# A change to a kernel

A Trainium2 kernel in raw Bass for eight cores. Each change is traced through the code before it is run; then its result is given, and at the end why.

## The inputs

From the reference program:

~~~python
D_MODEL = 4096
BATCH = 1
SEQ = 256
DEPTH = 2
CHUNK = 64
N_META = 16
EPS = 1e-6
NEG_INF = -1e30
A_HEADS = 32
A_KV_HEADS = 4
HEAD_DIM = 64
A_WIDTH = A_HEADS * HEAD_DIM
KV_WIDTH = A_KV_HEADS * HEAD_DIM
WINDOW = 128
WINDOW_CHUNKS = WINDOW // CHUNK
POOL_WINDOWS = (2, 4, 8, 16)
B_GROUPS = len(POOL_WINDOWS)
B_WIDTH = D_MODEL - A_WIDTH
B_GROUP_WIDTH = B_WIDTH // B_GROUPS
C_WIDTH = D_MODEL
CONV_WIDTH = 31
REL_BUCKETS = 32
REL_MAX_DIST = 128
N_EVEN = (DEPTH + 1) // 2
N_ODD = DEPTH // 2
AB_IN = A_WIDTH + 2 * KV_WIDTH + A_WIDTH + B_WIDTH + B_WIDTH
AB_SPLITS = (A_WIDTH, A_WIDTH + KV_WIDTH, A_WIDTH + 2 * KV_WIDTH,
             2 * A_WIDTH + 2 * KV_WIDTH, 2 * A_WIDTH + 2 * KV_WIDTH + B_WIDTH)
C_IN = 3 * C_WIDTH
kernel_name = "hybrid_swa_pool_conformer_trunk"
_drawn_inputs = setup_inputs
def setup_inputs(seed: int = 0) -> dict:
    key = jax.random.key(seed)
    ks = jax.random.split(key, 20)
    f32 = jnp.float32
    nrm = lambda k, shape, s: jax.random.normal(k, shape, f32) * s
    return {
        "x": nrm(ks[0], (BATCH, SEQ, D_MODEL), 1.0),
        "meta_tokens": nrm(ks[1], (N_META, D_MODEL), 1.0),
        "norm_g": 1.0 + nrm(ks[2], (DEPTH, D_MODEL), 0.02),
        "final_norm_g": 1.0 + nrm(ks[3], (D_MODEL,), 0.02),
        "rel_bias": nrm(ks[4], (REL_BUCKETS, A_HEADS), 0.5),
        "w_in_ab": nrm(ks[5], (N_EVEN, D_MODEL, AB_IN), D_MODEL ** -0.5),
        "attn_sinks": nrm(ks[6], (N_EVEN, A_HEADS), 0.5),
        "w_pool": nrm(ks[7], (N_EVEN, B_GROUPS, B_GROUP_WIDTH, B_GROUP_WIDTH), B_GROUP_WIDTH ** -0.5),
        "pool_scale": 1.0 + nrm(ks[8], (N_EVEN, B_WIDTH), 0.05),
        "w_out_ab": nrm(ks[9], (N_EVEN, A_WIDTH + B_WIDTH, D_MODEL), (A_WIDTH + B_WIDTH) ** -0.5),
        "w_in_c": nrm(ks[10], (N_ODD, D_MODEL, C_IN), D_MODEL ** -0.5),
        "dw_w": nrm(ks[11], (N_ODD, CONV_WIDTH, C_WIDTH), CONV_WIDTH ** -0.5),
        "dw_b": nrm(ks[12], (N_ODD, C_WIDTH), 0.02),
        "ln_g": 1.0 + nrm(ks[13], (N_ODD, C_WIDTH), 0.02),
        "ln_b": nrm(ks[14], (N_ODD, C_WIDTH), 0.02),
        "w_out_c": nrm(ks[15], (N_ODD, C_WIDTH, D_MODEL), C_WIDTH ** -0.5),
    }
def setup_inputs(seed=0):
    import zlib
    import numpy as np
    out = dict(_drawn_inputs(seed))
    spreads = {}
    factors = {'norm_g': 3.877,
     'final_norm_g': 8.048,
     'attn_sinks': 64.0,
     'pool_scale': 3.112,
     'dw_b': 4.754,
     'ln_g': 38.569,
     'ln_b': 37.122}
    for name, (base, spread) in spreads.items():
        noise = np.random.default_rng([zlib.crc32(name.encode()), seed]).standard_normal(out[name].shape)
        drawn = base * np.exp(spread * noise) if base else spread * noise
        out[name] = __import__('jax').numpy.asarray(drawn.astype(out[name].dtype))
    for name, factor in factors.items():
        out[name] = (out[name] * factor).astype(out[name].dtype)
    return out
~~~

## The kernel

This version passes the check below. Parts that the changes do not touch are left out, as marked.

~~~python
from contextlib import ExitStack
import math
import numpy as np
import concourse.bass as bass
from concourse import mybir
F32 = mybir.dt.float32
ALU = mybir.AluOpType
ACT = mybir.ActivationFunctionType
AX = mybir.AxisListType
P = 128
D = 4096
KB = D // P
META, SEQ, CHUNK = 16, 256, 64
HEADS, KV, HD = 32, 4, 64
SCALE = HD ** -0.5
TAPS = 31
POOL_W = (2, 4, 8, 16)
EPS = 1e-6
NEG = -1e30
# ... lines 20 to 26 stand in the diff
LEAD = 16
BAND = 3 * CHUNK
KEYS = BAND + META
OWN_AT = BAND - OWN
HN0 = OWN_AT - LEAD
HN = LEAD + OWN
SUMS = KEYS + GROUPS + 2
ROUNDS = 2 * GROUPS
HEADS_R = 4
PAIRS = 5
MORE = 3
ROW = 2
CH = 2048
STRIP = 512
STRIPS = CH // STRIP
UNITS = {"q": (1, 32), "kv": (1, 8), "ga": (1, 32), "gb": (1, 32), "u": (1, 32), "pool": (1, 4), "out0": (2, 32),
         "vg": (4, 32), "gc": (2, 32), "out1": (2, 32)}
STAGES = (("q", 0), ("ga", 0), ("gb", 0), ("u", 0), ("out0", 0), ("out0", 1), ("gc", 0),
          ("vg", 0), ("vg", 1), ("vg", 2), ("vg", 3), ("gc", 1), ("out1", 0), ("out1", 1))
# ... lines 46 to 51 stand in the diff
for _n, _k in (("g0", KB), ("mask", GROUPS * KEYS), ("inv", len(POOL_W) * OWN), ("sink", 2 * HEADS_R), ("g1", KB),
               ("lng", KB), ("lnb", KB), ("dwb", KB), ("pscale", KB // 2), ("dww", KB * TAPS)):
    COLS[_n] = NCOL
    NCOL += _k
EARLY = COLS["mask"]
MATS = ("ident", "same")
def streamed():
    order = []
    for name, k in STAGES:
        for j in range(NCH[name]):
            order.append((name, k, j))
            if (name, k, j) in KV_AFTER:
                order.append(("kv", 0, KV_AFTER[name, k, j]))
            if (name, k, j) == POOL_AFTER:
                order.extend(("pool", 0, i) for i in range(NCH["pool"]))
    return order
PLACE = {chunk: c for c, chunk in enumerate(streamed())}
def place(name, k, j):
    return PLACE[name, k, j]
def end(name, k):
    return place(name, k, NCH[name] - 1) + 1
def transfers():
    out, c = [], 0
    while c < CHUNKS:
        n = 1 if c < 2 or c >= CHUNKS - 2 else ROW
        out.append((c, n))
        c += n
    return out
def slots():
    free = [0] * PAIRS + [end("gb", 0)] * 2 + [end("u", 0)]
    slot, after = {}, {}
    for c in range(0, CHUNKS, ROW):
        pair = free.index(min(free))
        after[c] = free[pair]
        free[pair] = c + ROW
# ... lines 87 to 91 left out
for _c, _n in transfers():
    _count[SLOT[_c]] += 16
    LANDED.update({_c + _i: (SLOT[_c], _count[SLOT[_c]]) for _i in range(_n)})
def build(nc, works_in, wstream, xt, cols_in, bias_in, rows_in, mats_in, gf_in, out):
    with ExitStack() as ctx:
        def sb(name, shape):
            return ctx.enter_context(nc.sbuf_tensor(name, shape, F32))
        def sem(name):
            return ctx.enter_context(nc.semaphore(name))
        raw = sb("raw", [P, ROW * PAIRS, CH])
        cols = sb("cols", [P, NCOL])
        mats = sb("mats", [P, len(MATS), P])
        ones = sb("ones", [P, P])
        own_store = sb("own", [P, KB * HN])
        hown = own_store[:, :].rearrange("p (k t) -> p k t", k=KB)
        h1T = own_store[:, 0:KB * OWN].rearrange("p (k t) -> p k t", k=KB)
        small = sb("small", [P, 7, HEADS_R])
        mx, nm, sd, es, sm, tot, rec = (small[:, i, :] for i in range(7))
        rcol = sb("rstd_columns", [P, GROUPS + 2])
        root1 = sb("root1", [P, 3, GROUPS])
        root2 = sb("root2", [P, 3, NEW])
        root3 = sb("root3", [P, 3, 2])
        ssq = sb("ssq", [P, 2, GROUPS])
        ssum = sb("ssum", [P, GROUPS])
        ss2 = sb("ss2", [P, 2, 2])
        warm = sb("warm", [P, 1])
        zero = sb("zero", [P, 1])
        mu = sb("mu", [P, NEW])
        def carver(store, size):
            at = 0
            def carve(n, start=None):
                nonlocal at
                at = (at if start is None else start) + n
                assert at <= size
                return store[:, at - n:at]
            return carve
# ... lines 128 to 134 stand in the diff
        gf = work(2 * STRIP).rearrange("p (n c) -> p n c", n=2)
        d = work(GROUPS * STRIP).rearrange("p (g c) -> p g c", g=GROUPS)
        dT = work(GROUPS * STRIP).rearrange("p (g b c) -> p g b c", g=GROUPS, b=4)
        prod_store = work(NEW * TAPS, 4 * 2 * STRIP)
        prod = prod_store.rearrange("p (t s) -> p t s", t=NEW)
        ycT = work(KB * NEW).rearrange("p (k t) -> p k t", k=KB)
        more_w = work(ROW * CH, 4 * 2 * STRIP + 2 * CH)
        attn = carver(sb("attn", [P, 13696]), 13696)
        bias = attn(ROUNDS * HEADS_R * KEYS, 0).rearrange("p (e k) -> p e k", k=KEYS)
        q = attn(GROUPS * STRIP).rearrange("p (g c) -> p g c", g=GROUPS)
        ya = q
        qT = attn(GROUPS * STRIP).rearrange("p (g b c) -> p g b c", g=GROUPS, b=4)
        kT = attn(KV * KEYS).rearrange("p (s k) -> p s k", s=KV)
        v = attn(2 * KV * HD).rearrange("p (n c) -> p n c", n=2)
        lg_store = attn(HEADS_R * KEYS)
# ... lines 150 to 156 stand in the diff
        yb = attn(GROUPS * STRIP).rearrange("p (g c) -> p g c", g=GROUPS)
        more_a = [attn(ROW * CH) for _ in range(2)]
        junk = attn(STRIP)
        part = attn(4 * NEW).rearrange("p (i t) -> p i t", i=4)
        uT = attn(8 * OWN, 0).rearrange("p (k t) -> p k t", k=8)
        sg = attn(GROUPS * STRIP // 2).rearrange("p (g c) -> p g c", g=GROUPS)
        sgc = attn(2 * STRIP).rearrange("p (g c) -> p g c", g=2)
        y_store = attn(KB * NEW)
        y = y_store.rearrange("p (k t) -> p k t", k=KB)
        o = y_store.rearrange("p (n g c) -> p n g c", n=2, g=2)
        sqc = [half.rearrange("p (k t) -> p k t", k=KB // 2)
               for half in (prod_store[:, 0:KB // 2 * NEW], attn(KB // 2 * NEW, 0))]
# ... lines 169 to 173 left out
        def block_of(c, at, n):
            i = CH * (SLOT[c] % ROW) + at
            return pair_of_slots(c)[:, i:i + n]
        ps = ctx.enter_context(nc.psum_tensor("ps", [P, 8, STRIP], F32))
        def col(name, i=0, n=1):
            return cols[:, COLS[name] + i:COLS[name] + i + n]
        def mat(name):
            return mats[:, MATS.index(name), :]
        def blocks(name, k0, n, t):
# ... lines 183 to 189 stand in the diff
        bias_in_s = sem("bias_loaded")
        h_in = sem("residual_loaded")
        gf_in_s = sem("final_gain_loaded")
        ones_set = sem("ones_set")
        bias_ready = sem("bias_masked")
        sq_ready = sem("squares_ready")
        sq_added = sem("squares_added")
        xg_ready = sem("input_gained")
        sq_total = sem("squares_totalled")
        sq_summed = sem("squares_summed")
        var_ready = sem("var_ready")
        root_ready = sem("root_ready")
        rstd0_ready = sem("rstd0_ready")
        hn_ready = sem("own_normalised")
        pooled = sem("pooled")
        q_copied = sem("q_copied")
# ... lines 206 to 211 stand in the diff
        nm_ready = sem("neg_max_ready")
        sd_ready = sem("sink_diff_ready")
        exp_done = sem("exp_done")
        p_turned = sem("probs_turned")
        pt_ready = sem("probs_t_ready")
# ... lines 217 to 237 left out
        ln_mean_mm = sem("ln_mean_summed")
        parts_added = sem("ln_parts_added")
        centred = sem("ln_centred")
        squares_added = sem("ln_squares_added")
        ln_squared = sem("ln_squared")
        ln_var_mm = sem("ln_var_summed")
# ... lines 244 to 252 left out
        out_ready = [sem(f"out_ready{n}") for n in range(2)]
        out_done = sem("out_stored")
        dve_step = sem("dve_step")
        held = sem("held")
        block = ctx.enter_context(nc.Block())
# ... lines 258 to 278 stand in the diff
                sp.wait_ge(out_done, 64)
        @block.gpsimd
        def _(pool):
            with pool.If(pool.value_load(works_in, min_val=0, max_val=1) == 1):
                nc.gpsimd.memset(ones[:, :], 1.0).then_inc(ones_set, 1)
                nc.gpsimd.memset(zero[:, :], 0.0).then_inc(ones_set, 1)
                nc.gpsimd.memset(sq_all[:, KEYS:], 1.0).then_inc(ones_set, 1)
                pool.wait_ge(bias_in_s, 16)
                pool.wait_ge(cols_in_s, 16)
                for g in range(GROUPS):
                    rows = bias[:, 8 * g:8 * g + 8, :]
                    nc.gpsimd.tensor_tensor(rows, rows,
                                            col("mask", KEYS * g, KEYS).unsqueeze(1).broadcast_to([P, 8, KEYS]),
                                            ALU.add).then_inc(bias_ready, 1)
        @block.tensor
        def _(pe):
            with pe.If(pe.value_load(works_in, min_val=0, max_val=1) == 1):
# ... lines 296 to 302 stand in the diff
                            task()
                        if j == 0:
                            for s, n in free:
                                pe.wait_ge(s, n)
                            if onto is not None:
                                for i, g in enumerate(groups):
                                    nc.tensor.matmul(ps[:, bank + i, :], mat("ident"), onto(g), start=True, stop=False)
                        if j in ready:
                            pe.wait_ge(*ready[j])
# ... lines 312 to 317 stand in the diff
                                                      start=j == 0 and onto is None, stop=j == NCH[name] - 1)
                        mm.then_inc(chunks_used, 1)
                def own_x(kb, s, g):
                    return xT[:, kb, OWN_AT + TG * g:OWN_AT + TG * g + TG]
                def own(kb, s, g):
                    return hown[:, kb, LEAD + TG * g:LEAD + TG * g + TG]
# ... lines 324 to 366 stand in the diff
                            pe.wait_ge(s, n)
                        for b in range(4):
                            tr = nc.tensor.transpose(ps[:, bank, P * b:P * b + P], src[:, P * b:P * b + P],
                                                     mat("ident"))
                        tr.then_inc(done, 1)
                    return task
                def scores(r):
                    def task():
                        if r:
# ... lines 376 to 381 stand in the diff
                                for s in range(STRIPS):
                                    mm = nc.tensor.matmul(ps[TG * s:TG * s + TG, 6 + par, KEYS * b:KEYS * b + KEYS],
                                                          qT[rows, r // 2, 2 * (r % 2) + b, TG * s:TG * s + TG],
                                                          kT[rows, s, :], start=True, stop=True)
                        mm.then_inc(s_done, 1)
                    return task
                def probs_turn(r):
                    def task():
                        pe.wait_ge(exp_done, r + 1)
                        for e in range(HEADS_R):
                            nc.tensor.transpose(ps[:, 6, P * e:P * e + P], lg[:, e, 0:P], mat("ident"))
                            tr = nc.tensor.transpose(ps[0:KEYS - P, 7, P * e:P * e + P], lg[:, e, P:KEYS],
                                                     mat("ident"))
                        tr.then_inc(p_turned, 1)
                    return task
                def weighted_values(r):
                    def task():
                        pe.wait_ge(pt_ready, r + 1)
                        for e in range(HEADS_R):
                            par, b = e // 2, e % 2
                            for s in range(STRIPS):
                                out_ = ps[TG * s:TG * s + TG, 6, HD * (2 * b + par):HD * (2 * b + par) + HD]
                                lhs = slice(P * e + TG * s, P * e + TG * s + TG)
                                kv = slice(HD * s, HD * s + HD)
                                nc.tensor.matmul(out_, pt[:, 0, lhs], v[:, 0, kv], start=True, stop=False)
                                mm = nc.tensor.matmul(out_, pt[0:KEYS - P, 1, lhs], v[0:KEYS - P, 1, kv],
                                                      start=False, stop=True)
                        mm.then_inc(pv_done, 1)
                    return task
                def pool_products():
                    pe.wait_ge(dT_ready, GROUPS)
                    for j in range(NCH["pool"]):
                        c = place("pool", 0, j)
                        landed(c)
                        for g in range(GROUPS):
                            for s in range(STRIPS):
                                mm = nc.tensor.matmul(ps[TG * s:TG * s + TG, 3 + g, :], dT[:, g, j, TG * s:TG * s + TG],
                                                      block_of(c, STRIP * s, STRIP),
                                                      start=j == 0, stop=j == NCH["pool"] - 1)
                        mm.then_inc(chunks_used, 1)
                def hidden_sums():
                    pe.wait_ge(h_squared, 2 * GROUPS)
                    for n in range(2):
                        mm = nc.tensor.matmul(ps[:, 6, 0:GROUPS], mat("same"), ssq[:, n, :], start=n == 0, stop=n == 1)
                    mm.then_inc(rms1_mm, 1)
                def token_sums(parts, bank, done, *waits):
                    def task():
                        for s, n in waits:
                            pe.wait_ge(s, n)
                        for i, src in enumerate(parts):
                            mm = nc.tensor.matmul(ps[:, bank, 0:NEW], ones[:, :], src, start=i == 0,
                                                  stop=i == len(parts) - 1)
# ... lines 434 to 454 stand in the diff
                     ready={0: (yaT_ready, 3), 16: (ybT_ready, 3)}, hooks={
                    2: [turn(6, d[:, 0, :], d_turned, (d_copied, 1))],
                    3: [turn(7, d[:, 1, :], d_turned, (d_copied, 2))],
                    5: [turn(6, d[:, 2, :], d_turned, (d_copied, 3), (dT_ready, 1))],
                    8: [pool_products]})
                unit("out0", 1, 3, lambda kb, s, g: yT[:, kb, TG * g:TG * g + TG], every, free=((yb_ready, 3),))
                def h1(kb, s, g):
                    return h1T[:, kb, TG * g:TG * g + TG]
                unit("gc", 0, 0, h1, every[1:], free=((h_ready, 3),), ready={0: (h1T_ready, 3), 16: (h1T_ready, 6)},
                     hooks={16: [hidden_sums]})
                unit("vg", 0, 3, h1, every, free=((h_ready, 6),))
                unit("vg", 1, 0, h1, every, free=((gate_c, 2),))
# ... lines 467 to 474 stand in the diff
                unit("out1", 0, 0, yc, every[1:], free=((u_ready, 12),), onto=lambda g: h[:, g, 0, :],
                     ready={0: (yc_ready, 1), 16: (yc_ready, 2)})
                def first_sums():
                    pe.wait_ge(h2_squared, 2)
                    pe.wait_ge(centred, 1)
                    nc.tensor.matmul(ps[:, 7, 0:2], mat("same"), ss2[:, 0, :], start=True, stop=False)
                unit("out1", 1, 3, yc, every[1:], free=((gate_c, 4),), onto=lambda g: h[:, g, 1, :],
                     hooks={6: [first_sums]})
                pe.wait_ge(h2_squared, 4)
                nc.tensor.matmul(ps[:, 7, 0:2], mat("same"), ss2[:, 1, :], start=False, stop=True).then_inc(rms2_mm, 1)
        @block.vector
        def _(dve):
            works = dve.value_load(works_in, min_val=0, max_val=1)
            with dve.If(works == 0):
                idle = raw[0:1, :, :]
                nc.vector.memset(idle, 0.0).then_inc(held, 1)
                for i in range(HOLD):
                    dve.wait_ge(held, i + 1)
                    nc.vector.tensor_tensor(idle, idle, idle, ALU.mult).then_inc(held, 1)
                dve.wait_ge(held, HOLD + 1)
            with dve.If(works == 1):
                steps = 0
                def after(ins):
                    nonlocal steps
                    steps += 1
                    ins.then_inc(dve_step, 1)
                    return steps
                def variance(src, r):
                    nc.vector.tensor_scalar(r[:, 0, :], src, 1.0 / D, EPS, ALU.mult, ALU.add).then_inc(var_ready, 1)
# ... lines 504 to 513 left out
                def pool_tokens(k0):
                    src = hown[:, k0:k0 + 4, :]
                    a, w = src, 1
                    for f in range(4):
# ... lines 518 to 527 left out
                        ins = nc.vector.tensor_tensor(dst, dst, src[:, :, LEAD:], ALU.subtract)
                    ins.then_inc(pooled, 1)
                def softmax_max(r):
# ... lines 531 to 534 left out
                    nc.vector.scalar_tensor_tensor(
                        lg.rearrange("p (a b) k -> p a (b k)", a=2), ps[:, 6:8, 0:2 * KEYS], SCALE,
                        bias[:, HEADS_R * r:HEADS_R * r + HEADS_R, :].rearrange("p (a b) k -> p a (b k)", a=2),
                        ALU.mult, ALU.add).then_inc(s_out, 1)
                    dve.wait_ge(s_out, r + 1)
                    i = after(nc.vector.tensor_reduce(mx, lg, AX.X, ALU.max))
# ... lines 541 to 543 left out
                    nc.vector.tensor_scalar(nm, mx, -1.0, None, ALU.mult).then_inc(nm_ready, 1)
# ... lines 545 to 551 left out
                def attention_out(r, i):
                    dve.wait_ge(pv_done, r + 1)
                    dve.wait_ge(dve_step, i)
                    at = 256 * (r % 2)
                    nc.vector.tensor_tensor(
                        ya[:, r // 2, at:at + 256].rearrange("p (b a c) -> p b a c", b=2, a=2),
                        ps[:, 6, 0:256].rearrange("p (b a c) -> p b a c", b=2, a=2),
                        rec.rearrange("p (a b) -> p b a", a=2).unsqueeze(3).broadcast_to([P, 2, 2, HD]),
                        ALU.mult).then_inc(ya_out, 1)
                def group(x, k0, g, n=16):
                    return x[:, k0:k0 + n, TG * g:TG * g + TG]
# ... lines 563 to 584 stand in the diff
                                            ALU.mult).then_inc(hn_ready, 1)
                dve.wait_ge(chunks_used, end("kv", 0))
                for kv in range(KV):
                    rows = slice(64 * (kv % 2), 64 * (kv % 2) + 64)
                    at = KEYS * (kv // 2)
                    for half in range(2):
                        ins = nc.vector.tensor_tensor(kT[64 * half:64 * half + 64, kv, :], ps[rows, 6, at:at + KEYS],
                                                      root0[rows, 2, 0:KEYS], ALU.mult)
                ins.then_inc(kT_ready, 1)
                dve.wait_ge(cols_in_s, 16)
                dve.wait_ge(hn_ready, 4)
                for i in range(2):
                    pool_tokens(4 * i)
                dve.wait_ge(kT_ready, 1)
                for r in range(ROUNDS):
                    dve.wait_ge(bias_ready, r // 2 + 1)
# ... lines 601 to 603 left out
                for g in range(GROUPS):
                    dve.wait_ge(gate_a, g + 1)
                    dve.wait_ge(ya_out, ROUNDS)
                    nc.vector.tensor_tensor(ya[:, g, :], ya[:, g, :], sga[:, g, :], ALU.mult).then_inc(ya_ready, 1)
# ... lines 608 to 610 left out
                dve.wait_ge(chunks_used, end("pool", 0))
                for g in range(GROUPS):
                    dve.wait_ge(gate_b, g + 1)
                    nc.vector.tensor_tensor(yb[:, g, :], ps[:, 3 + g, :], yb[:, g, :], ALU.mult).then_inc(yb_ready, 1)
# ... lines 615 to 622 left out
                def hidden(n):
                    dve.wait_ge(chunks_used, end("out0", n))
# ... lines 625 to 627 left out
                def hidden_t(n):
# ... lines 629 to 632 left out
                    for g in range(GROUPS):
                        dve.wait_ge(dve_step, i - GROUPS + 1 + g)
                        nc.vector.tensor_tensor(group(h1T, 16 * n, g), group(h1T, 16 * n, g),
                                                blocks("g1", 16 * n, 16, TG), ALU.mult).then_inc(h1T_ready, 1)
# ... lines 637 to 646 left out
                def glu(i):
                    bank = 3 - 3 * (i % 2)
                    for g in range(GROUPS):
                        dve.wait_ge(sig_done, GROUPS * i + g + 1)
                        nc.vector.scalar_tensor_tensor(sg[:, g, :], ps[:, bank + g, 0:STRIP // 2], root1[:, 2, g:g + 1],
                                                       sg[:, g, :], ALU.mult, ALU.mult).then_inc(u_ready, 1)
# ... lines 653 to 659 left out
                def convolve(i):
                    dve.wait_ge(uT_ready, GROUPS * (i + 1))
                    for f in range(8):
                        k0 = 8 * i + f
                        first = uT[:, f, OWN - NEW - TAPS + 1:OWN]
# ... lines 665 to 672 left out
                    nc.vector.tensor_tensor(yn, yn, blocks("dwb", 8 * i, 8, NEW), ALU.add).then_inc(conv_done, 1)
                    dve.wait_ge(conv_done, i + 1)
                    nc.vector.tensor_reduce(part[:, i, :], by_token(yn), AX.X, ALU.add).then_inc(parts_added, 1)
# ... lines 676 to 685 left out
                dve.wait_ge(ln_mean_mm, 1)
# ... lines 687 to 689 left out
                for n in range(2):
                    dve.wait_ge(ln_squared, n + 1)
                    nc.vector.tensor_reduce(part[:, n, :], by_token(sqc[n]), AX.X, ALU.add)\
                        .then_inc(squares_added, 1)
                dve.wait_ge(ln_var_mm, 1)
# ... lines 695 to 701 left out
                nc.vector.tensor_tensor(y, y, blocks("lnb", 0, KB, NEW), ALU.add).then_inc(ln_scaled, 1)
                dve.wait_ge(ln_silu, 1)
                for n in range(2):
# ... lines 705 to 707 left out
                    k = slice(16 * n, 16 * n + 16)
                    nc.vector.tensor_tensor(ycT[:, k, :], ycT[:, k, :], y[:, k, :], ALU.mult).then_inc(yc_ready, 1)
                dve.wait_ge(gf_in_s, 16)
                for n in range(2):
                    for g in range(2):
                        dve.wait_ge(h2_squared, 2 * n + g + 1)
                        nc.vector.tensor_tensor(o[:, n, g, :], ps[:, 3 * n + g, :], gf[:, n, :], ALU.mult)\
                            .then_inc(h2_gained, 1)
                dve.wait_ge(rms2_mm, 1)
                variance(ps[:, 7, 0:2], root3)
                inverse_root(4, root3).then_inc(rstd2_ready, 1)
                dve.wait_ge(rstd2_ready, 1)
                for g in range(2):
                    nc.vector.tensor_scalar(o[:, 0, g, :], o[:, 0, g, :], root3[:, 2, g:g + 1], None, ALU.mult)\
                        .then_inc(out_ready[0], 1)
        @block.scalar
        def _(act):
            with act.If(act.value_load(works_in, min_val=0, max_val=1) == 1):
                def copy(dst, src, done):
                    nc.scalar.activation(dst, src, ACT.Copy).then_inc(done, 1)
                def root(k, r):
# ... lines 729 to 756 stand in the diff
                        nc.scalar.activation(lg[:, e, :], lg[:, e, :], ACT.Exp, bias=nm[:, e:e + 1],
                                             accum_out=sm[:, e:e + 1])
                    act.wait_ge(sd_ready, r + 1)
                    nc.scalar.activation(es, sd, ACT.Exp).then_inc(exp_done, 1)
                def probs_t(r):
                    act.wait_ge(p_turned, r + 1)
                    nc.scalar.activation(pt[0:KEYS - P, 1, :], ps[0:KEYS - P, 7, :], ACT.Copy)
                    copy(pt[:, 0, :], ps[:, 6, :], pt_ready)
# ... lines 765 to 767 left out
                act.wait_ge(chunks_used, end("ga", 0))
                for g in range(GROUPS):
                    nc.scalar.activation(sga[:, g, :], ps[:, 3 + g, :], ACT.Silu).then_inc(gate_a, 1)
# ... lines 771 to 773 left out
                act.wait_ge(chunks_used, end("gb", 0))
                for g in range(GROUPS):
                    nc.scalar.activation(yb[:, g, :], ps[:, g, :], ACT.Silu).then_inc(gate_b, 1)
                act.wait_ge(chunks_used, end("u", 0))
                act.dma_start(h.rearrange("p g n c -> p (g n c)"), rows_in).then_inc(h_in, 16)
                act.dma_start(gf.rearrange("p n c -> p (n c)"), gf_in).then_inc(gf_in_s, 16)
                for g in range(GROUPS):
                    copy(d[:, g, :], ps[:, 3 + g, :], d_copied)
# ... lines 782 to 795 left out
                def gate(i):
                    act.wait_ge(chunks_used, end("vg", i))
                    if i:
                        act.wait_ge(uT_ready, GROUPS * i)
                    bank = 3 - 3 * (i % 2)
# ... lines 801 to 803 left out
                def gate_silu(n):
                    act.wait_ge(chunks_used, end("gc", n))
# ... lines 806 to 814 left out
                for n in range(2):
                    k = slice(16 * n, 16 * n + 16)
                    nc.scalar.activation(sqc[n], y[:, k, :], ACT.Square).then_inc(ln_squared, 1)
# ... lines 818 to 821 left out
                for n in range(2):
# ... lines 823 to 825 left out
                    act.wait_ge(chunks_used, end("out1", n))
# ... lines 827 to 856 left out
def kernel(**inputs):
# ... lines 858 to 863 left out
    turn = np.arange(D).reshape(2, STRIPS, KB // 2, TG).swapaxes(1, 2).reshape(D)
    glu = w_c[:, 0:2 * D].reshape(D, 2, 2, STRIPS, 2, STRIP // 2).transpose(0, 2, 4, 3, 1, 5).reshape(D, 2 * D)
    kv = w_ab[:, 2048:2560].reshape(8, 4, P, STRIP).transpose(0, 2, 1, 3).reshape(8, P, CH)
# ... lines 867 to 880 left out
    mats = np.stack([np.eye(P), t[:, None] == t[None]], 1).astype(np.float32)
# ... lines 882 to 884 left out
    for core in range(CORES):
        keys, queries, mask, bucket, inv = worker_tables(core // 2)
        xt = tokens[far + keys].T.reshape(KB, P, KEYS).transpose(1, 0, 2)
        rows = tokens[far + queries].reshape(GROUPS, TG, 2, STRIPS, STRIP).transpose(3, 1, 0, 2, 4).reshape(P, -1)
        bias = a["rel_bias"][bucket][:, :, heads].reshape(GROUPS, TG, KEYS, 4, 8).transpose(3, 1, 0, 4, 2)
        cols = np.concatenate([chan(a["norm_g"][0]), strips(mask).reshape(P, -1),
# ... lines 891 to 908 left out
~~~

## The check

Each version is built for the chip and then run in the instruction-level simulator with its race detector on. The run must end, and the outputs must be finite and agree with the reference within bounds. A version can fail by a data race, a semaphore race, a deadlock, NaN or inf, wrong values, a read of memory that it has not written, or a refusal by the build. The simulator fills memory that was never written with NaN and refuses most reads of bytes that still belong to an earlier tile.

## Change 1, to the kernel above

~~~diff
--- before.py
+++ after.py
@@ -20,7 +20,7 @@
 CORES = 8
 WORKERS = CORES // 2
 NEW = SEQ // WORKERS
-HOLD = 51
+HOLD = 53
 TG = 32
 GROUPS = 3
 OWN = GROUPS * TG
@@ -46,6 +46,8 @@
 NCH = {name: n for name, (_, n) in UNITS.items()}
 CHUNKS = sum(k * n for k, n in UNITS.values())
 POOL_AFTER = ("out0", 0, 7)
+X_PARTS = ((0, 1), (1, 3)) + tuple((4 * g, 4) for g in range(1, 8))
+X_BEFORE = {0: (0,), 1: (1,), 2: (2,), **{5 * g - 3 - (5 * g - 3) % 2: (g + 1,) for g in range(2, 8)}}
 KV_AFTER = {("q", 0, 4 * j + 3): j for j in range(UNITS["kv"][1])}
 COLS = {}
 NCOL = 0
@@ -128,7 +130,7 @@
         work = carver(sb("work", [P, 4 * KB * OWN]), 4 * KB * OWN)
         xT = work(KB * KEYS, 0).rearrange("p (k t) -> p k t", k=KB)
         sq = work(2 * 4 * KEYS).rearrange("p (s k t) -> p s k t", s=2, k=4)
-        sq_sum = work(8 * KEYS).rearrange("p (g t) -> p g t", g=8)
+        sq_sum = work(len(X_PARTS) * KEYS).rearrange("p (g t) -> p g t", g=len(X_PARTS))
         sq_all = work(2 * P)
         hp = work(4 * KB * OWN, 0).rearrange("p (f k t) -> p f k t", f=4, k=KB)
         h = work(GROUPS * 2 * STRIP, 0).rearrange("p (g n c) -> p g n c", g=GROUPS, n=2)
@@ -150,7 +152,9 @@
         lg = lg_store.rearrange("p (e k) -> p e k", e=HEADS_R)
         root0 = lg_store[:, 0:3 * SUMS].rearrange("p (i k) -> p i k", i=3)
         pt = attn(2 * STRIP).rearrange("p (n c) -> p n c", n=2)
-        sga = attn(GROUPS * STRIP).rearrange("p (g c) -> p g c", g=GROUPS)
+        sga_store = attn(GROUPS * STRIP)
+        sga = sga_store.rearrange("p (g c) -> p g c", g=GROUPS)
+        vT = sga_store[:, 0:2 * KEYS].rearrange("p (b k) -> p b k", b=2)
         pa = attn(4 * HN).rearrange("p (k t) -> p k t", k=4)
         pb = attn(4 * HN).rearrange("p (k t) -> p k t", k=4)
         yT = attn(KB * OWN, 0).rearrange("p (k t) -> p k t", k=KB)
@@ -183,7 +187,7 @@
             return col(name, k0, n).unsqueeze(2).broadcast_to([P, n, t])
         raw_full = [sem(f"raw_full{s}") for s in range(ROW * (PAIRS + MORE))]
         chunks_used = sem("chunks_used")
-        x_loaded = [sem(f"x_loaded{g}") for g in range(8)]
+        x_loaded = [sem(f"x_loaded{g}") for g in range(len(X_PARTS))]
         gain_in = sem("gain_loaded")
         cols_in_s = sem("columns_loaded")
         mats_in_s = sem("matrices_loaded")
@@ -206,6 +210,8 @@
         q_turned = sem("q_turned")
         qT_ready = sem("qT_ready")
         kT_ready = sem("kT_ready")
+        vT_copied = sem("values_copied")
+        v_turned = sem("values_turned")
         v_ready = sem("v_ready")
         s_done = sem("scores_done")
         s_out = sem("scores_out")
@@ -258,21 +264,16 @@
         @block.sync
         def _(sp):
             with sp.If(sp.value_load(works_in, min_val=0, max_val=1) == 1):
-                def x_load(g):
-                    sp.dma_start(xT[:, 4 * g:4 * g + 4, :], xt[:, 4 * g:4 * g + 4, :]).then_inc(x_loaded[g], 16)
-                x_load(0)
-                for i, (c, n) in enumerate(transfers()):
+                for c, n in transfers():
+                    for part_ in X_BEFORE.get(c, ()):
+                        k0, kn = X_PARTS[part_]
+                        sp.dma_start(xT[:, k0:k0 + kn, :], xt[:, k0:k0 + kn, :]).then_inc(x_loaded[part_], 16)
                     if USED_BEFORE.get(c):
                         if SLOT[c] >= ROW * PAIRS:
                             sp.wait_ge(yaT_ready, GROUPS)
                         sp.wait_ge(chunks_used, USED_BEFORE[c])
                     sp.dma_start(block_of(c, 0, n * CH), wstream[:, c:c + n, :].rearrange("p n w -> p (n w)"))\
                         .then_inc(raw_full[SLOT[c]], 16)
-                    if i < 5:
-                        x_load(i + 1)
-                    if i == 4:
-                        x_load(6)
-                        x_load(7)
                 for g in range(2):
                     sp.wait_ge(out_ready[0], g + 1)
                     sp.dma_start(out[:, 0, g, :], o[:, 0, g, :]).then_inc(out_done, 16)
@@ -296,7 +297,7 @@
                 def landed(c):
                     slot, count = LANDED[c]
                     pe.wait_ge(raw_full[slot], count)
-                def unit(name, k, bank, stationary, groups, free=(), hooks=(), ready=(), onto=None):
+                def unit(name, k, bank, stationary, groups, free=(), late=(), hooks=(), ready=(), onto=None):
                     hooks, ready = dict(hooks), dict(ready)
                     for j in range(NCH[name]):
                         for task in hooks.get(j, ()):
@@ -312,6 +313,8 @@
                         c = place(name, k, j)
                         landed(c)
                         for i, g in enumerate(groups):
+                            if j == 0 and i in late:
+                                pe.wait_ge(*late[i])
                             for s in range(STRIPS):
                                 mm = nc.tensor.matmul(ps[TG * s:TG * s + TG, bank + i, :], stationary(j, s, g),
                                                       block_of(c, STRIP * s, STRIP),
@@ -324,43 +327,35 @@
                 def input_sums():
                     pe.wait_ge(ones_set, 3)
                     pe.wait_ge(sq_total, 1)
-                    nc.tensor.matmul(ps[:, 5, 0:KEYS], ones[:, :], sq_all[:, 0:KEYS], start=True, stop=True)
+                    nc.tensor.matmul(ps[:, 3, 0:KEYS], ones[:, :], sq_all[:, 0:KEYS], start=True, stop=True)
                     for g in range(GROUPS):
                         for s in range(STRIPS):
                             at = OWN_AT + TG * g
-                            nc.tensor.matmul(ps[TG * s:TG * s + TG, 5, KEYS + g:KEYS + g + 1], sq_all[:, at:at + TG],
+                            nc.tensor.matmul(ps[TG * s:TG * s + TG, 3, KEYS + g:KEYS + g + 1], sq_all[:, at:at + TG],
                                              ones[:, 0:1], start=True, stop=True)
                     for i in range(2):
                         at = KEYS + GROUPS + i
-                        mm = nc.tensor.matmul(ps[:, 5, at:at + 1], sq_all[:, P * i:P * i + P], ones[:, 0:1],
+                        mm = nc.tensor.matmul(ps[:, 3, at:at + 1], sq_all[:, P * i:P * i + P], ones[:, 0:1],
                                               start=True, stop=True)
                     mm.then_inc(sq_summed, 1)
-                def nothing(bank, first):
-                    return nc.tensor.matmul(ps[:, bank, :], ones[:, :], zero[:, :].broadcast_to([P, STRIP]),
-                                            start=first, stop=not first)
                 def keys_values(j):
                     def task():
-                        if j == 0:
-                            pe.wait_ge(ones_set, 3)
-                            nothing(6, True)
-                            nothing(7, True)
                         c = place("kv", 0, j)
                         landed(c)
-                        for kk in range(4):
-                            kb = 4 * j + kk
-                            w = block_of(c, STRIP * kk, STRIP)
-                            for b in range(2):
-                                nc.tensor.matmul(ps[:, 6, KEYS * b:KEYS * b + KEYS], w[:, P * b:P * b + P],
-                                                 xT[:, kb, :], start=False, stop=False)
-                            nc.tensor.matmul(ps[:, 7, 0:KV * HD], xT[:, kb, 0:P], w[:, KV * HD:],
-                                             start=False, stop=False)
-                            mm = nc.tensor.matmul(ps[0:KEYS - P, 7, KV * HD:], xT[:, kb, P:KEYS], w[:, KV * HD:],
-                                                  start=False, stop=False)
-                        if j == NCH["kv"] - 1:
-                            nothing(6, False)
-                            mm = nothing(7, False)
+                        for kb in range(4 * j, 4 * j + 4):
+                            for b, bank in enumerate((6, 7, 4, 5)):
+                                mm = nc.tensor.matmul(ps[:, bank, 0:KEYS], block_of(c, STRIP * (kb % 4) + P * b, P),
+                                                      xT[:, kb, :], start=kb == 0, stop=kb == KB - 1)
                         mm.then_inc(chunks_used, 1)
                     return task
+                def values_turn():
+                    pe.wait_ge(vT_copied, 2)
+                    pe.wait_ge(qT_ready, 2)
+                    for b in range(2):
+                        nc.tensor.transpose(ps[:, 7, P * b:P * b + P], vT[:, b, 0:P], mat("ident"))
+                        tr = nc.tensor.transpose(ps[0:KEYS - P, 7, KV * HD + P * b:KV * HD + P * b + P],
+                                                 vT[:, b, P:KEYS], mat("ident"))
+                    tr.then_inc(v_turned, 1)
                 def turn(bank, src, done, *waits):
                     def task():
                         for s, n in waits:
@@ -376,6 +371,7 @@
                             pe.wait_ge(ya_out, r)
                         else:
                             pe.wait_ge(qT_ready, GROUPS)
+                            pe.wait_ge(v_ready, 1)
                         for par in range(2):
                             rows = slice(64 * par, 64 * par + 64)
                             for b in range(2):
@@ -434,21 +430,22 @@
                         mm.then_inc(done, 1)
                     return task
                 every = tuple(range(GROUPS))
-                unit("q", 0, 0, own_x, every, ready={4 * g: (xg_ready, g + 1) for g in range(8)},
-                     hooks={**{4 * g + 4: [keys_values(g)] for g in range(7)}, 14: [input_sums]})
+                unit("q", 0, 0, own_x, every, ready={k0: (xg_ready, g + 1) for g, (k0, _) in enumerate(X_PARTS)},
+                     hooks={**{4 * g + 4: [keys_values(g)] for g in range(7)}, 30: [input_sums]})
                 keys_values(7)()
                 pe.wait_ge(mats_in_s, 16)
-                unit("ga", 0, 3, own, every, free=((var_ready, 1),), ready={0: (hn_ready, 4)}, hooks={
+                unit("ga", 0, 3, own, every, free=((var_ready, 1),), late={1: (vT_copied, 1), 2: (vT_copied, 2)}, ready={0: (hn_ready, 4)}, hooks={
                     2: [turn(6, q[:, 0, :], q_turned, (q_copied, 1), (kT_ready, 1))],
-                    3: [turn(7, q[:, 1, :], q_turned, (q_copied, 2), (v_ready, 1))],
+                    3: [turn(7, q[:, 1, :], q_turned, (q_copied, 2))],
+                    5: [values_turn],
                     6: [turn(6, q[:, 2, :], q_turned, (q_copied, 3), (qT_ready, 1))],
                     9: [scores(0)], 12: [probs_turn(0)], 14: [weighted_values(0)],
                     16: [scores(1)], 19: [probs_turn(1)], 21: [weighted_values(1)],
                     23: [scores(2)], 26: [probs_turn(2)], 28: [weighted_values(2)], 30: [scores(3)]})
                 unit("gb", 0, 0, own, every, free=((q_copied, 3),), hooks={
-                    1: [probs_turn(3)], 3: [weighted_values(3)],
-                    5: [scores(4)], 8: [probs_turn(4)], 10: [weighted_values(4)],
-                    12: [scores(5)], 15: [probs_turn(5)], 17: [weighted_values(5)]})
+                    2: [probs_turn(3)], 4: [weighted_values(3)],
+                    6: [scores(4)], 9: [probs_turn(4)], 11: [weighted_values(4)],
+                    13: [scores(5)], 16: [probs_turn(5)], 18: [weighted_values(5)]})
                 unit("u", 0, 3, lambda kb, s, g: hp[:, s, kb, TG * g:TG * g + TG], every, free=((gate_a, 3),),
                      ready={0: (pooled, 8)})
                 unit("out0", 0, 0, lambda kb, s, g: yT[:, kb, TG * g:TG * g + TG], every, free=((gate_b, 3),),
@@ -467,8 +464,8 @@
                 unit("vg", 2, 3, h1, every, free=((u_ready, 3),))
                 unit("vg", 3, 0, h1, every, free=((u_ready, 6),))
                 unit("gc", 1, 3, h1, every[1:], free=((u_ready, 9),), hooks={
-                    19: [token_sums([part[:, i, :] for i in range(4)], 7, ln_mean_mm, (parts_added, 4))],
-                    23: [token_sums([part[:, i, :] for i in range(2)], 6, ln_var_mm, (squares_added, 2),
+                    22: [token_sums([part[:, i, :] for i in range(4)], 7, ln_mean_mm, (parts_added, 4))],
+                    25: [token_sums([part[:, i, :] for i in range(2)], 6, ln_var_mm, (squares_added, 2),
                                     (rms1_out, 1))]})
                 def yc(kb, s, g):
                     return ycT[:, kb, TG * (g - 1):TG * g]
@@ -563,22 +560,22 @@
                 def turned(dst, src):
                     return nc.vector.transpose(dst, src.rearrange("p (b c) -> p b c", c=TG))
                 dve.wait_ge(gain_in, 16)
-                for g in range(8):
+                for g, (k0, n) in enumerate(X_PARTS):
                     dve.wait_ge(sq_ready, g + 1)
-                    k = slice(4 * g, 4 * g + 4)
-                    nc.vector.tensor_tensor(xT[:, k, :], xT[:, k, :], blocks("g0", 4 * g, 4, KEYS), ALU.mult)\
+                    k = slice(k0, k0 + n)
+                    nc.vector.tensor_tensor(xT[:, k, :], xT[:, k, :], blocks("g0", k0, n, KEYS), ALU.mult)\
                         .then_inc(xg_ready, 1)
-                    nc.vector.tensor_reduce(sq_sum[:, g, :], sq[:, g % 2, :, :].rearrange("p k t -> p t k"), AX.X,
+                    nc.vector.tensor_reduce(sq_sum[:, g, :], sq[:, g % 2, 0:n, :].rearrange("p k t -> p t k"), AX.X,
                                             ALU.add).then_inc(sq_added, 1)
-                dve.wait_ge(sq_added, 8)
+                dve.wait_ge(sq_added, len(X_PARTS))
                 nc.vector.tensor_reduce(sq_all[:, 0:KEYS], sq_sum.rearrange("p g t -> p t g"), AX.X, ALU.add)\
                     .then_inc(sq_total, 1)
                 dve.wait_ge(sq_summed, 1)
-                variance(ps[:, 5, 0:SUMS], root0)
+                variance(ps[:, 3, 0:SUMS], root0)
                 i = after(inverse_root(1, root0))
                 dve.wait_ge(dve_step, i)
                 nc.vector.tensor_copy(rcol[:, :], root0[:, 2, KEYS:SUMS]).then_inc(rstd0_ready, 1)
-                dve.wait_ge(xg_ready, 8)
+                dve.wait_ge(xg_ready, len(X_PARTS))
                 for i in range(4):
                     nc.vector.tensor_tensor(hown[:, 8 * i:8 * i + 8, :], xT[:, 8 * i:8 * i + 8, HN0:HN0 + HN],
                                             root0[:, 2, HN0:HN0 + HN].unsqueeze(1).broadcast_to([P, 8, HN]),
@@ -729,28 +726,32 @@
                     act.wait_ge(var_ready, k)
                     nc.scalar.activation(r[:, 2, :], r[:, 0, :], ACT.Sqrt).then_inc(root_ready, 1)
                 act.dma_start(cols[:, 0:EARLY], cols_in[:, 0:EARLY]).then_inc(gain_in, 16)
-                for g in range(8):
+                for g, (k0, n) in enumerate(X_PARTS):
                     act.wait_ge(x_loaded[g], 16)
                     if g >= 2:
                         act.wait_ge(sq_added, g - 1)
-                    nc.scalar.activation(sq[:, g % 2, :, :], xT[:, 4 * g:4 * g + 4, :], ACT.Square)\
-                        .then_inc(sq_ready, 1)
-                act.wait_ge(chunks_used, place("q", 0, 12))
-                act.dma_start(mats[:, :, :], mats_in).then_inc(mats_in_s, 16)
-                act.dma_start(cols[:, EARLY:], cols_in[:, EARLY:]).then_inc(cols_in_s, 16)
-                act.dma_start(bias, bias_in).then_inc(bias_in_s, 16)
+                    nc.scalar.activation(sq[:, g % 2, 0:n, :], xT[:, k0:k0 + n, :], ACT.Square).then_inc(sq_ready, 1)
+                    if g == 6:
+                        act.dma_start(mats[:, :, :], mats_in).then_inc(mats_in_s, 16)
+                        act.dma_start(cols[:, EARLY:], cols_in[:, EARLY:]).then_inc(cols_in_s, 16)
+                        act.dma_start(bias, bias_in).then_inc(bias_in_s, 16)
                 root(1, root0)
-                act.wait_ge(chunks_used, end("q", 0))
+                act.wait_ge(chunks_used, end("kv", 0))
+                for b in range(2):
+                    copy(vT[:, b, :], ps[:, 4 + b, 0:KEYS], vT_copied)
                 act.wait_ge(rstd0_ready, 1)
                 for g in range(GROUPS):
                     nc.scalar.activation(q[:, g, :], ps[:, g, :], ACT.Copy, scale=rcol[:, g:g + 1]).then_inc(q_copied, 1)
-                act.wait_ge(chunks_used, end("kv", 0))
+                def queries_t(g, bank):
+                    act.wait_ge(q_turned, g + 1)
+                    copy(qT[:, g, :, :].rearrange("p b c -> p (b c)"), ps[:, bank, :], qT_ready)
+                queries_t(0, 6)
+                queries_t(1, 7)
+                act.wait_ge(v_turned, 1)
                 nc.scalar.activation(v[0:KEYS - P, 1, :], ps[0:KEYS - P, 7, KV * HD:], ACT.Copy,
                                      scale=rcol[0:KEYS - P, 4:5])
                 nc.scalar.activation(v[:, 0, :], ps[:, 7, 0:KV * HD], ACT.Copy, scale=rcol[:, 3:4]).then_inc(v_ready, 1)
-                for g, bank in enumerate((6, 7, 6)):
-                    act.wait_ge(q_turned, g + 1)
-                    copy(qT[:, g, :, :].rearrange("p b c -> p (b c)"), ps[:, bank, :], qT_ready)
+                queries_t(2, 6)
                 def exps(r):
                     act.wait_ge(nm_ready, r + 1)
                     for e in range(HEADS_R):
~~~

### Trace

1. The diff in order.
   - `HOLD` goes from 51 to 53 (idle cores only).
   - `X_PARTS` and `X_BEFORE` cut the xT load into nine parts.
   - `sq_sum` and `x_loaded` grow to nine.
   - `sga_store` is named, and `vT` lies over its first columns.
   - New semaphores are `vT_copied` and `v_turned`.
   - The sync queue issues x parts before chosen transfers.
   - `unit` gains `late`.
   - `input_sums` moves from bank 5 to bank 3.
   - `nothing` is removed. `keys_values` now writes banks 6, 7, 4, 5, columns 0:KEYS each.
   - `values_turn` is new and writes bank 7. `scores` also waits on `v_ready`.
   - Hooks change in units q, ga, gb and gc.
   - DVE loops over nine parts, and its variance reads bank 3.
   - ACT issues mats/cols/bias DMAs at g == 6, copies vT from banks 4 and 5, then fills qT and v in a new order.

2. X parts. They are (0,1), (1,3), (4,4), (8,4) ... (28,4), covering kb 0..31 once. `X_BEFORE` keys for g = 2..7 are 7-1=6, 12, 17-1=16, 22, 27-1=26 and 32, carrying parts 3..8. Do all keys meet a transfer start? Transfers start at 0, 1, 2, 4, 6 and so on in twos, with 460 chunks in all, so 0, 1, 2, 6, 12, 16, 22, 26 and 32 are all hit. Part g+1 is first needed by q block 4g at stream place 5g, and it is issued before place 5g-3. The transfers ahead of it wait only for chunks about ten places back. No cycle.

3. Readiness. `ready={k0: (xg_ready, g + 1)}` gives 0:1, 1:2, 4:3 ... 28:9. `keys_values(0)` runs at hook 4, after q block 3, and uses kb 0..3, covered by xg_ready 2. `keys_values(7)` runs after block 31. The sq slot g % 2 is refilled after `sq_added` reaches g-1, meaning part g-2 has been reduced. For g = 8 that is 7. Closed.

4. Space in `work`, in elements: xT 32*208 = 6656, sq 1664, sq_sum 9*208 = 1872, sq_all 256, total 10448 of 12288. vT takes 416 of 1536 columns of `sga_store`. Fits.

5. `input_sums` at hook 30 waits for `ones_set` 3 and `sq_total` 1. All nine parts are demanded by q block 28 anyway, so the wait is met. Bank 3 is read by DVE in `variance(ps[:, 3, 0:SUMS], root0)`, which increments `var_ready`. Unit ga waits for `(var_ready, 1)` before writing bank 3. Closed by that wait.

6. Banks 4 and 5 hold transposed values. ACT waits for `end("kv", 0)` = 40, then `copy(vT[:, b, :], ps[:, 4 + b, 0:KEYS], vT_copied)`. Unit ga writes bank 4 after `vT_copied` 1 and bank 5 after 2, through `late`. ACT needs nothing from ga at that point. Closed.

7. `values_turn`: it waits for `vT_copied` 2 and `qT_ready` 2, so bank 7's q transpose has been read. It writes vT tokens 0:128 to columns 0:256 and tokens 128:208 to partitions 0:80, columns 256:512. ACT's two v reads use exactly these. ACT reaches `v_turned` after queries_t(0) and queries_t(1), which depend on ga hooks 2 and 3, before hook 5. queries_t(2) follows hook 6. `scores(0)` waits for `qT_ready` 3 and `v_ready` 1 before touching banks 6 and 7. sga overwrites vT only after `v_turned` and the end of ga. No deadlock or race here.

8. The earlier bias DMA goes to attn columns 0:6656. q starts at 6656, and the later overlays (uT, yT) are used far on. mats and cols[EARLY:] have their own bytes. Closed.

9. Keys. The old code wrote `ps[:, 6, KEYS * b:KEYS * b + KEYS]` for b = 0, 1, so bank 6 held both key halves at columns 0:208 and 208:416. The new loop `enumerate((6, 7, 4, 5))` writes `ps[:, bank, 0:KEYS]`: b = 0 to bank 6 and b = 1 to bank 7, each in columns 0:208. Who reads them? The DVE lines after the `hn_ready` products lie outside every hunk: `at = KEYS * (kv // 2)` and `ps[rows, 6, at:at + KEYS]`. By hand:
   - kv = 0: rows 0:64, columns 0:208. Correct.
   - kv = 1: rows 64:128, columns 0:208. Correct.
   - kv = 2: rows 0:64, at = 208, bank 6, columns 208:416.
   - kv = 3: rows 64:128, the same columns.

   The b = 1 keys are in bank 7, which nothing reads for kT.

10. Has anything else written bank 6, columns 208:416, before that read? Before `end("kv", 0)` the PE writes banks 0..2 (q), 3 (sums), and 6, 7, 4, 5 in columns 0:208. The former `nothing(6, True)`, which covered the full bank, is gone. `turn(6, q[:, 0, :], ...)` would write the whole bank, but it waits for `(kT_ready, 1)`, which the last kT instruction increments. The PE is in order, so later tasks cannot precede it. As the Trainium skill's PSUM page states, a matmul writes its own output columns, and `first_mm` clears status bits and not data, so `start=True` in columns 0:208 puts nothing in 208:416. ACT and DVE write none of these bytes in the printed lines.

11. Effect: the kv = 2 multiply reads PSUM bytes never written, on every schedule. The simulator holds NaN there, so kT[:, 2:4, :] would become NaN and the scores on partition strips 2 and 3 would follow. Finite wrong values are ruled out, because the bytes are not stale data.

12. Remaining places: hooks shifted in gb keep the order probs_turn, weighted_values, scores. The gc sums at 22 and 25 only run later. `zero` may be idle now, but `ones_set` still reaches 3. `HOLD` adds matching waits. All benign.

13. Weighing: synchronisation of the new vT path closes. The certain fault is the unchanged kT read of bank 6 at column 208 against keys now placed in bank 7. It comes early, before any score. The forecast is a failure as a read of never-written PSUM at that multiply. If the simulator only reports the contents, the same fault would show as NaN.

Verdict before the run: it reads memory that it has not written, or goes out of bounds (chance of passing: 3 in 100).

### Result

The version read memory that it had not written, or went out of bounds.

~~~text
RuntimeError: Attempt to read data for psum tensor ps (id: 1) accessed memory that's uninitialized
~~~

## Trying a fix

Step 9 of the trace found this fault. The uninitialized bytes of `ps` are bank 6, columns 208:416, read for `kv` 2 and 3 through `at = KEYS * (kv // 2)`. The key loop over banks `(6, 7, 4, 5)` set it off. The reader must take bank `6 + kv // 2`, columns 0:KEYS.

~~~diff
--- before.py
+++ after.py
@@ -584,7 +584,7 @@
                 for kv in range(KV):
                     rows = slice(64 * (kv % 2), 64 * (kv % 2) + 64)
-                    at = KEYS * (kv // 2)
+                    bank = 6 + kv // 2
                     for half in range(2):
-                        ins = nc.vector.tensor_tensor(kT[64 * half:64 * half + 64, kv, :], ps[rows, 6, at:at + KEYS],
+                        ins = nc.vector.tensor_tensor(kT[64 * half:64 * half + 64, kv, :], ps[rows, bank, 0:KEYS],
                                                       root0[rows, 2, 0:KEYS], ALU.mult)
                 ins.then_inc(kT_ready, 1)
~~~

Both key halves are now read where `keys_values` completed them. The new read of bank 7 precedes `kT_ready`; the turn into bank 6 at ga hook 2 waits for that count, and the bank 7 turn follows it on the PE, so no overwrite can overtake the read. No count or space changes. The remaining risk is a second fault in the values path or in left-out lines, hidden by the early stop; the traced waits make that unlikely. Chance of passing: 88 in 100.

The patched version passed the check.

The run confirms the forecast: with `bank = 6 + kv // 2` and columns 0:KEYS the check passes, and no second fault showed; the patched version was not run on a chip. The patch cures the fault and gives up no overlap and no part of the change. `zero` has no printed reader left, yet its memset still supplies one of the three `ones_set` counts, which is harmless.

## Why change 1 failed

PSUM must be written before it is read: that rule comes from the message, and the bank arithmetic from the code. Before the change the refused columns were written by `nothing(6, True)` and `nothing(6, False)`, which cover the whole bank, and by the b = 1 key matmul. The change removed the first two and moved the third to bank 7.

A chip would be harmed too. By the Trainium skill's PSUM page, PSUM keeps what earlier kernels left, so two of the four kv heads would get wrong keys (not run).

The trace in hindsight. The forecast was right. Step 9 decided it by setting the new banks against the unchanged `ps[rows, 6, at:at + KEYS]`, and step 10 excluded the other printed writers.

Step 8 is false in two numbers: "attn columns 0:6656" and "q starts at 6656". `bias` holds `ROUNDS * HEADS_R * KEYS` = 6 * 4 * 208 = 4992 columns, so it fills 0:4992 and q starts at 4992. Its conclusion stands, since the two do not overlap.

The result settles step 13's doubt between a refused read and a later NaN: the read was refused. The patched version keeps the lines that steps 2 to 7 traced, and its pass agrees with them.

To carry over. When a change gives a matmul result a new bank or column offset, evaluate every unchanged reader of the old place for each loop value, and check whether a removed filler matmul was also what had written those bytes.
